# A change to a kernel

A Trainium2 kernel in Tile for eight cores. Each change is traced through the code before it is run; then its result is given, and at the end why.

## The inputs

From the reference program:

~~~python
D_MODEL = 1024
BATCH = 1
SEQ = 256
DEPTH = 2
CTX_LEN = 256
GRID_W = 64
GLA_HEADS = 4
GLA_KEY = D_MODEL // 2
GLA_VAL = D_MODEL
GLA_DK = GLA_KEY // GLA_HEADS
GLA_DV = GLA_VAL // GLA_HEADS
GLA_GATE_RANK = 16
GLA_TAU = 16.0
GLA_CHUNK = 64
MLA_HEADS = D_MODEL // 128
MLA_Q_RANK = 3 * D_MODEL // 8
MLA_KV_RANK = D_MODEL // 4
MLA_NOPE = 128
MLA_ROPE = 64
MLA_V = 128
MLA_SCALE = (MLA_NOPE + MLA_ROPE) ** -0.5
ROPE_F = MLA_ROPE // 4
ROPE_BASE = 10000.0
Q_BLOCK = 128
CONV_CH = D_MODEL
CONV_WIDTH = 31
D_FF = 128 * ((8 * D_MODEL // 3 + 127) // 128)
FFN_CONV_WIDTH = 3
DN_ALPHA = (2.0 * DEPTH) ** 0.25
DN_BETA = (8.0 * DEPTH) ** -0.25
NORM_EPS = 1e-6
IN_SPLITS = (GLA_KEY, GLA_KEY, GLA_VAL, GLA_VAL, GLA_GATE_RANK, GLA_GATE_RANK,
             MLA_Q_RANK, MLA_KV_RANK, MLA_ROPE, 2 * CONV_CH, 3 * D_MODEL)
N_IN = sum(IN_SPLITS)
kernel_name = 'hybrid_gla_mla_conformer_dit_trunk'
~~~

The reference program's inputs, by name, type and shape, before any split over the cores:

~~~text
x: bfloat16 [1, 256, 1024]
c: bfloat16 [1, 1024]
ctx: bfloat16 [1, 256, 1024]
c_ctx: bfloat16 [1024]
w_ada: bfloat16 [2, 1024, 6144]
b_ada: bfloat16 [2, 6144]
w_in: bfloat16 [2, 1024, 8928]
b_in: bfloat16 [2, 8928]
gla_wa_f: bfloat16 [2, 16, 512]
gla_ba_f: bfloat16 [2, 512]
gla_wa_b: bfloat16 [2, 16, 512]
gla_ba_b: bfloat16 [2, 512]
gla_norm_g: bfloat16 [2, 1024]
gla_wo: bfloat16 [2, 1024, 1024]
mla_q_norm: bfloat16 [2, 384]
mla_kv_norm: bfloat16 [2, 256]
mla_wuq: bfloat16 [2, 384, 1536]
mla_wukv: bfloat16 [2, 256, 2048]
mla_wo: bfloat16 [2, 1024, 1024]
conv_dw: bfloat16 [2, 31, 1024]
conv_db: bfloat16 [2, 1024]
conv_ln_g: bfloat16 [2, 1024]
conv_ln_b: bfloat16 [2, 1024]
conv_wo: bfloat16 [2, 1024, 1024]
w_out: bfloat16 [2, 1024, 1024]
ln1_g: bfloat16 [2, 1024]
ln1_b: bfloat16 [2, 1024]
ffn_wup: bfloat16 [2, 1024, 5632]
ffn_dw: bfloat16 [2, 3, 5632]
ffn_db: bfloat16 [2, 5632]
ffn_wdown: bfloat16 [2, 2816, 1024]
ln2_g: bfloat16 [2, 1024]
ln2_b: bfloat16 [2, 1024]
~~~

## The kernel

This version passes the check below. Parts that the changes do not touch are left out, as marked.

~~~python
from contextlib import contextmanager
import numpy as np
import ml_dtypes
import concourse.bass as bass
import concourse.tile as tile
from concourse import mybir
BF = mybir.dt.bfloat16
F32 = mybir.dt.float32
I32 = mybir.dt.int32
I16 = mybir.dt.int16
U8 = mybir.dt.uint8
F16 = mybir.dt.float16
AF = mybir.ActivationFunctionType
ALU = mybir.AluOpType
AX = mybir.AxisListType
GROUPS = [list(range(8))]
L = 2
ALPHA = (2.0 * L) ** 0.25
EPS = 1e-6
MLA_SCALE = (128 + 64) ** -0.5
NLV = 7
OQ, OK, OV, OR = 0, 512, 1024, 2048
OGATE, OLAT, OKR, OCA, OCG, OMG = 3072, 3104, 3744, 3808, 4832, 5856
R_LN1G, R_LN1B, R_LN2G, R_LN2B, R_CLG, R_CLB = 0, 8, 16, 24, 32, 40
R_GN, R_CDB, R_DW, R_FDB, R_FDW, R_MB = 48, 49, 50, 81, 87, 105
# ... lines 26 to 41 left out
def _level_masks():
# ... lines 43 to 45 left out
    s = np.arange(128)
    for lv in range(NLV):
        half = 64 >> lv
        for t in range(128):
            b = (t // (2 * half)) * 2 * half + half
            lo, hi = b - half, b + half
            if t < b:
                mf[(s > t) & (s < b), lv, t] = 1
                mb[(s >= t) & (s < b), lv, t] = 1
                sel[t, lv, b:hi] = 1
            else:
                mb[(s >= b) & (s < t), lv, t] = 1
                mf[(s >= b) & (s <= t), lv, t] = 1
                sel[t, lv, lo:b] = 1
    sel[s, NLV, s] = 1
    sm = np.zeros((128, 5, 128), np.float32)
# ... lines 62 to 69 left out
def _rope_tables():
# ... lines 71 to 73 left out
    col = np.tile(np.arange(64, dtype=np.float32), 4)
# ... lines 75 to 83 left out
class K:
    def __init__(self, tc, ins, outs, pools):
        self.tc, self.nc, self.ins, self.out = tc, tc.nc, ins, outs[0]
        self.cp, self.wp, self.ap, self.pp = pools
        self.pid = self.nc.sync.partition_id()
        self.pida = self.nc.scalar.partition_id()
        self.Wl = {}
    def dbg(self, n, a):
        pass
    def ps(self, tag="a", dt=F32, shape=(128, 512)):
        bufs = {"a": 4, "b": 2, "s": 2}[tag]
        return self.pp.tile(list(shape), dt, name=f"ps{tag}", tag=f"ps{tag}", bufs=bufs)
    def t(self, shape, dt, name, bufs=1, tag=None):
        return self.sp.tile(list(shape), dt, name=name, tag=tag or name, bufs=bufs)
    def tp(self, shape, dt, name, tag=None):
        return self.ap.tile(list(shape), dt, name=name, tag=tag or name, bufs=1)
    def tw(self, shape, dt, name, tag):
        return self.wp.tile(list(shape), dt, name=name, tag=tag, bufs=1)
    @contextmanager
    def stage(self, name):
        with self.tc.tile_pool(name=name, bufs=1, reuse_waits="tile") as sp:
            self.sp = sp
            yield
    def ld(self, out, in_, eng=None):
        (eng or self.nc.sync).dma_start(out=out, in_=in_)
    def ldk(self, out, src, split=1):
        n = out.shape[2] // split
        for k in range(out.shape[1]):
            for q in range(split):
                self.nc.sync.dma_start(out=out[:, k, q * n : (q + 1) * n], in_=src[:, k, q * n : (q + 1) * n])
    def hold(self, t, after):
        if after is not None:
            d = t[0:1]
            while len(d.shape) > 2:
                d = d[:, 0]
            self.nc.gpsimd.tensor_copy(out=d[:, 0:1], in_=after)
    def in_order(self):
        return self.tc.manual_schedule(engines={mybir.EngineType.SP})
    def a2a(self, dst, src):
        with self.tc.collective(replica_groups=GROUPS, shared_outs=[dst], sems=1) as cc:
            (r,) = cc.sems
            inc = cc.remote_dma_broadcast_einops(dst, src, remote_sem=r, rearrange="R p S f -> S p R f")
            cc.wait_inc(r, inc, acquire=[dst])
    def ag(self, dst, src):
        with self.tc.collective(replica_groups=GROUPS, shared_outs=[dst], sems=1) as cc:
            (r,) = cc.sems
            inc = cc.remote_dma_broadcast_einops(dst, src, remote_sem=r, repeat="R p f -> S p R f")
            cc.wait_inc(r, inc, acquire=[dst])
    def rsqrt_steps(self, x, n, nm, its=2):
# ... lines 133 to 144 left out
    def run(self, g):
        while True:
            try:
                next(g)
            except StopIteration as e:
                return e.value
    def rsqrt(self, *args):
        return self.run(self.rsqrt_steps(*args))
    def turns(self, gs):
        gs = list(gs)
        while gs:
            for g in list(gs):
                try:
                    next(g)
                except StopIteration:
                    gs.remove(g)
    def consts(self):
# ... lines 162 to 165 left out
        def const(name, arr, dt):
            d = nc.inline_tensor(arr, name="cst_" + name)
            t = cp.tile(list(arr.shape), dt, name="c_" + name)
            return d, t
# ... lines 170 to 180 left out
        ro = cp.tile([64, 2, 32], F32, name="c_ropeo")
        c["ropeo"], c["cto"], c["sto"] = ro, ro[:, 0], ro[:, 1]
        self.idh = cp.tile([128, 128], F16, name="idh")
        self.one1 = cp.tile([128, 128], BF, name="one1")
        nc.vector.memset(self.one1[:], 1.0)
        self.oneN = cp.tile([128, 128], BF, name="oneN")
        nc.vector.memset(self.oneN[:], 1.0 / 1024.0)
        self.oneR = cp.tile([1, 128], BF, name="oneR")
        nc.vector.memset(self.oneR[:], 1.0)
    def ldc(self, name, eng=None):
        d, t = self.cd[name]
        self.ld(t[:], d[:], eng)
    def win(self, l, off, n, name, eng=None, after=None):
        t = self.wp.tile([128, 8, n], BF, name=name, tag=name)
        self.hold(t, after)
        self.ld(t[:], self.ins["w_in"][l, :, bass.ds(off, n)].rearrange("(k p) c -> p k c", p=128), eng)
        return t
    def load_ba(self, l, eng):
        ins, pid = self.ins, (self.pida if eng is self.nc.scalar else self.pid)
        pr = self.wp.tile([6, 128], BF, name="pr3", tag="pr3")
        self.ld(pr[0:2, :], ins["b_ada"][l, bass.ds(pid * 256, 256)].rearrange("(r c) -> r c", c=128), eng)
        self.ld(pr[2:6, :], ins["b_ada"][l, bass.ds(pid * 512 + 2048, 512)].rearrange("(r c) -> r c", c=128), eng)
        self.pr3 = pr
    def turn3(self, l):
        nc = self.nc
        pt = self.ps("s", BF, (128, 6))
        nc.tensor.transpose(pt[:], self.pr3[:], self.c["idn"][0:6, 0:6])
        self.pc3 = self.tp([128, 6], F32, f"pct{l}")
        nc.vector.tensor_copy(out=self.pc3[:], in_=pt[:])
    def load_rows2(self, l, eng, me=None):
        ins, pid, nc = self.ins, (self.pida if eng is self.nc.scalar else self.pid), self.nc
        pr = self.wp.tile([32, 128], BF, name="pr2", tag="pr2")
        (me or nc.gpsimd).memset(pr[:], 0.0)
        b = ins["b_in"]
        def rows(r, n, src, c0=0, w=128):
            self.ld(pr[r : r + n, c0 : c0 + w], src, eng)
# ... lines 217 to 233 left out
        pc = self.tp([128, 32], F32, f"pcs{l}")
# ... lines 235 to 242 left out
    def load_rows(self, l, me=None):
        ins, pid, nc = self.ins, self.pid, self.nc
        pr = self.wp.tile([128, 128], BF, name="pr", tag="pr")
        (me or nc.gpsimd).memset(pr[:], 0.0)
        def rows(r, n, src):
            self.ld(pr[r : r + n, :], src)
        rows(R_DW, 31, ins["conv_dw"][l])
        rows(R_CDB, 1, ins["conv_db"][l].unsqueeze(0))
        rows(R_GN, 1, ins["gla_norm_g"][l].unsqueeze(0))
# ... lines 252 to 260 left out
    def turn(self, l):
        nc, pr = self.nc, self.pr
        pt = self.ps("s", BF, (128, 128))
        nc.tensor.transpose(pt[:], pr[:], self.c["idn"][:])
        pc = self.tp([128, 128], F32, f"pc{l}")
        nc.vector.tensor_copy(out=pc[:], in_=pt[:])
        self.pc = pc
    def load_ada(self, l, part, after=None):
        w = self.ins["w_ada"]
        if part == 0:
            self.ada = self.tw([128, 8, 768], BF, "ada", "w_out" if l == 0 else "conv_wo")
            self.hold(self.ada, after)
            self.ld(self.ada[:, :, 0:256], w[l, :, bass.ds(self.pid * 256, 256)].rearrange("(k p) c -> p k c", p=128))
        else:
            self.ldk(self.ada[:, :, 256:768], w[l, :, bass.ds(self.pid * 512 + 2048, 512)].rearrange("(k p) c -> p k c", p=128))
    def load_t1(self, l, after=None):
        t1 = self.tw([128, 8, 736], BF, "w_t1", "gla_wo")
        self.hold(t1, after)
        self.ldk(t1[:], self.ins["w_in"][l, :, OGATE : OGATE + 736].rearrange("(k p) c -> p k c", p=128))
        self.Wl[l] = {"t1": t1}
    def load_win(self, l, after=None):
        pid, ins, wp, W = self.pid, self.ins, self.wp, self.Wl[l]
# ... lines 283 to 286 left out
        wa = wp.tile([128, 256], BF, name="wa", tag="wa")
# ... lines 288 to 291 left out
        ba = wp.tile([128, 128], BF, name="ba", tag="ba")
        self.ld(ba[:], ins["b_in"][l, bass.ds(pid * 128 + OV, 128)].unsqueeze(0).broadcast_to([128, 128]))
        W["wa"], W["ba"] = wa, ba
    def load_win2(self, l):
        pid, W = self.pid, self.Wl[l]
        W["a"] = self.win(l, pid * 128 + OCA, 128, "w_a")
        W["g"] = self.win(l, pid * 128 + OCG, 128, "w_g")
    def load_win3(self, l):
        pid, W, wp, ins = self.pid, self.Wl[l], self.wp, self.ins
        wukv = wp.tile([128, 2, 256], BF, name="wukv", tag="wukv")
        self.ld(wukv[:], ins["mla_wukv"][l].rearrange("(k p) c -> p k c", p=128))
        wuq = wp.tile([128, 3, 192], BF, name="wuq", tag="wuq")
        self.ld(wuq[:], ins["mla_wuq"][l].rearrange("(k p) c -> p k c", p=128))
        W["uq"], W["ukv"] = wuq, wukv
    def load_win4(self, l):
        pid, W = self.pid, self.Wl[l]
        W["r"] = self.win(l, pid * 128 + OR, 128, "w_r")
        W["ma"] = self.win(l, pid * 128 + OMG, 128, "w_ma")
        W["mc"] = self.win(l, pid * 128 + OMG + 2048, 128, "w_mc")
    def load_wo(self, l, nm, after=None):
        t = self.wp.tile([128, 8, 1024], BF, name=nm, tag=nm)
        self.hold(t, after)
        self.ldk(t[:], self.ins[nm][l].rearrange("(k p) c -> p k c", p=128), 2)
        self.Wl[l][nm] = t
    def load_ffn(self, l, after):
        wu = self.wp.tile([128, 2, 8, 352], BF, name="wup", tag="wup")
        self.hold(wu, after)
        for gv in range(2):
            src = self.ins["ffn_wup"][l, :, bass.ds(self.pid * 352 + gv * 2816, 352)].rearrange("(k p) c -> p k c", p=128)
            for k in range(0, 8, 2):
                self.ld(wu[:, gv, k : k + 2], src[:, k : k + 2])
        wd = self.wp.tile([128, 3, 1024], BF, name="wdn", tag="wdn")
        self.ld(wd[:, 0:2, :], self.ins["ffn_wdown"][l, 0:256].rearrange("(k p) c -> p k c", p=128))
        self.ld(wd[:, 2, :], self.ins["ffn_wdown"][l, 224:352])
        self.Wl[l]["up"], self.Wl[l]["dn"] = wu, wd
    def cond(self):
        nc = self.nc
        cr = self.cp.tile([16, 128], BF, name="cr")
        self.ld(cr[0:8, :], self.ins["c"][0].rearrange("(k c) -> k c", c=128), nc.scalar)
        self.ld(cr[8:16, :], self.ins["c_ctx"].rearrange("(k c) -> k c", c=128), nc.scalar)
        tw = self.tp([128, 16], F32, "cth")
        nc.scalar.activation(out=tw[0:1, 0:1], in_=self.oneR[0:1, 0:1], func=AF.Tanh)
        self.cr = cr
    def cond2(self):
# ... lines 336 to 346 left out
        sc = self.cp.tile([128, 8, 2, 2], F16, name="silu_c")
# ... lines 348 to 351 left out
    def mod_part(self, l, part):
        return self.mod_ag(self.mod_mm(l, part))
# ... lines 354 to 366 left out
    def mod_ag(self, m):
        ms, n, nm = m
        md = self.tp([128, 8, 2 * n], F32, nm)
        self.ag(md[:], ms[:])
        return md[:].rearrange("p R (j s) -> p (R j) s", s=2)
# ... lines 372 to 391 left out
    def bcs(self, ap, s):
        return ap[:, :, s : s + 1].broadcast_to([128, 8, 32])
    def bcf(self, ap, F):
        return ap.unsqueeze(2).broadcast_to([128, 8, F])
    def bct(self, ap, F):
        return ap.unsqueeze(1).broadcast_to([128, 8, F])
    def split(self, hi, lo, x):
        self.nc.scalar.activation(out=hi, in_=x, func=AF.Copy)
        self.nc.vector.tensor_tensor(out=lo, in0=x, in1=hi, op=ALU.subtract)
    def ln_sums(self, z, zb, F, tq):
        nc = self.nc
        zq = self.t([128, 8, F], BF, "ln_zq", tag=tq)
        nc.scalar.activation(out=zq[:], in_=z[:], func=AF.Square)
        ps = self.ps("s", F32, (128, 2 * F))
        for j in range(8):
            nc.tensor.matmul(ps[:, 0:F], self.oneN[:], zb[:, j], start=(j == 0), stop=(j == 7))
        for j in range(8):
            nc.tensor.matmul(ps[:, F : 2 * F], self.oneN[:], zq[:, j], start=(j == 0), stop=(j == 7))
        return ps
# ... lines 411 to 439 left out
        def own(mean):
            v.tensor_tensor(out=zm[:], in0=z[:], in1=self.bct(mean[:], F), op=ALU.subtract)
            yield
            v.tensor_tensor(out=u[:], in0=zm[:], in1=g, op=ALU.mult)
# ... lines 444 to 447 left out
    def own_h(self, t, b, s):
        v = self.nc.vector
        sl = slice(32 * s, 32 * s + 32)
        h = self.hown
        v.tensor_tensor(out=h[:, :, 0, sl], in0=t[:], in1=self.bcs(b, s), op=ALU.add)
        u = self.tp([128, 8, 32], F32, f"hf{s}")
        v.tensor_tensor(out=u[:], in0=self.bcs(b, s), in1=h[:, :, 0, sl], op=ALU.subtract)
        v.tensor_tensor(out=h[:, :, 1, sl], in0=u[:], in1=t[:], op=ALU.add)
    def wo_mm(self, ps, w, x, n):
        for fo in range(8):
            o = ps[:, fo * n : (fo + 1) * n]
            for ft in range(8):
                m = x(ft)
                oo = o if len(m.shape) == 2 else o.rearrange("p (h t) -> p h t", h=m.shape[1])
                self.nc.tensor.matmul(oo, w[:, ft, fo * 128 : (fo + 1) * 128], m, start=(ft == 0), stop=(ft == 7))
    def new_h(self, nm, ns=2):
        self.H = self.tp([128, 2, 8, 256], F16, nm, "H") if nm in ("H0", "H1") else self.t([128, ns, 8, 256], F16, "H2")
        H = self.H
        self.hs = lambda ft, s: H[:, :, ft] if s is None else H[:, s, ft]
        self.ht = lambda ft, i: H[:, i // 2, ft, (i % 2) * 128 : (i % 2) * 128 + 128]
    def gather_h(self, h, s):
        dst = self.H[:, s].rearrange("p k (R t) -> p k R t", R=8)
        with self.tc.collective(replica_groups=GROUPS, shared_outs=[dst], sems=1) as cc:
            (r,) = cc.sems
            inc = cc.remote_dma_broadcast_einops(dst, h, remote_sem=r, repeat="R p k t -> S p k R t")
            cc.wait_inc(r, inc, acquire=[dst])
    def proj(self, w, c0, m, s, tag="a"):
        n = 512 if s is None else 256
        ps = self.ps(tag)
        for k in range(8):
            self.nc.tensor.matmul(ps[:m, :n], w[:, k, c0 : c0 + m], self.hs(k, s), start=(k == 0), stop=(k == 7))
        return ps
    def ag_nat(self, dst, src, ss):
        d = dst[:, :, ss[0] * 256 : (ss[-1] + 1) * 256]
        with self.tc.collective(replica_groups=GROUPS, shared_outs=[d], sems=1) as cc:
            (r,) = cc.sems
            inc = 0
            for i, s in enumerate(ss):
                inc += cc.remote_dma_broadcast_einops(
                    dst[:, :, s * 256 : (s + 1) * 256].rearrange("p k (R t) -> p k R t", R=8), src[:, :, i * 32 : (i + 1) * 32],
                    remote_sem=r, repeat="R p k t -> S p k R t")
            cc.wait_inc(r, inc, acquire=[d])
    def swap(self, dst, src, after, op):
        sv = src.rearrange("p k (a h f) -> p k a h f", h=2, f=16)
        dv = dst.rearrange("p k (a h f) -> p k a h f", h=2, f=16)
        op(dst[0:1, 0, 0:64:16], after)
        for h in range(2):
            for a_ in range(2):
                op(dv[:, :, a_, h], sv[:, :, a_, 1 - h])
    def make_kp(self, l, after):
        kp = self.wp.tile([128, 8, 64], BF, name="w_kp", tag="w_kp")
        self.swap(kp[:], self.Wl[l]["t1"][:, :, 672:736], after, lambda o, i: self.nc.scalar.activation(out=o, in_=i, func=AF.Copy))
        self.Wl[l]["kp"] = kp
    def t1_mm(self, ss):
        hw, F, t0 = self.hown, 32 * len(ss), 32 * ss[0]
        def mm(o, w, n=F):
            for h in range(2):
                for k in range(8):
                    self.nc.tensor.matmul(o, w(k), hw[:, k, h, t0 : t0 + n], start=(k == 0 and h == 0), stop=(k == 7 and h == 1))
        return mm, F
    def latents(self, l, ss, KG):
        nc, W, pc, c = self.nc, self.Wl[l], self.pc2, self.c
# ... lines 510 to 531 left out
        nc, W, pc = self.nc, self.Wl[l], self.pc2
# ... lines 533 to 537 left out
            mm(pl[:, j * F : (j + 1) * F], lambda k: W["t1"][:, k, 32 + j * 128 : 160 + j * 128])
        bc5 = lambda r: pc[:, r : r + 5].unsqueeze(2).broadcast_to([128, 5, F])
        lf = self.t([128, 5, F], F32, "latf" + nm)
        v.tensor_tensor(out=lf[:], in0=pl[:, 0 : 5 * F].rearrange("p (j t) -> p j t", j=5), in1=bc5(R2_LAT), op=ALU.add)
        sq = self.t([128, 5, F], F32, "latq" + nm)
        a.activation(out=sq[:], in_=lf[:], func=AF.Square)
        sh = self.t([128, 2, 5, F], BF, "latqs" + nm, tag="qn" if ss[0] == 0 else "kn")
        sqs = (sh[:, 0], sh[:, 1].bitcast(F16))
        v.tensor_copy(out=sqs[0], in_=sq[:])
        v.tensor_tensor(out=sqs[1], in0=sq[:], in1=sqs[0], op=ALU.subtract)
        pss = self.ps("s", F32, (128, 2, F))
        for g, (j0, j1) in enumerate(((0, 3), (3, 5))):
            for j in range(j0, j1):
                for h in range(2):
                    pe.matmul(pss[:, g], self.one1[:], sqs[h][:, j], start=(j == j0 and h == 0), stop=(j == j1 - 1 and h == 1))
        v.tensor_tensor(out=lf[:], in0=lf[:], in1=bc5(R2_QN), op=ALU.mult)
        ms = self.t([128, 2, F], F32, "latms" + nm)
        v.tensor_scalar(out=ms[:, 0], in0=pss[:, 0], scalar1=1.0 / 384, scalar2=EPS, op0=ALU.mult, op1=ALU.add)
        v.tensor_scalar(out=ms[:, 1], in0=pss[:, 1], scalar1=1.0 / 256, scalar2=EPS, op0=ALU.mult, op1=ALU.add)
        rs = self.rsqrt(ms[:].rearrange("p g t -> p (g t)"), 2 * F, "", 3)
        for g, (j0, j1) in enumerate(((0, 3), (3, 5))):
            v.tensor_tensor(out=lf[:, j0:j1], in0=lf[:, j0:j1], in1=rs[:, g * F : (g + 1) * F].unsqueeze(1).broadcast_to([128, j1 - j0, F]), op=ALU.mult)
        ls = self.t([128, 5, 2, F], F16, "lats" + nm)
        self.split(ls[:, :, 0], ls[:, :, 1], lf[:])
        self.ag_nat(LAT[:].rearrange("p j h t -> p (j h) t"), ls[:].rearrange("p j h t -> p (j h) t"), ss)
    def stage1(self, l):
        self.W = self.Wl[l]
        nc, W, c = self.nc, self.W, self.c
        v, a, pe = nc.vector, nc.scalar, nc.tensor
        last = l == L - 1
        st = 0 if last else None
        n = 256 if last else 512
        ns = 1 if last else 2
        F = 32 * ns
        col = lambda r: pc[:, r : r + 1]
        col2 = lambda r: self.pc2[:, r : r + 1]
        def shard(t):
            return t[:].rearrange("p S (s t) -> p s S t", s=ns)
        def nat(ap):
            return ap.rearrange("p (s S t) -> p s S t", s=ns, S=8)
        KG = self.t([128, 2, 512], F16, "KG")
        LAT = self.t([128, 5, 2, 512], F16, "LAT")
        kT = self.t([128, 512], F16, "kT")
        qT = self.t([128, 512], F16, "qT")
        vt = self.t([128, 4, 128], F16, "vt")
        sp = self.t([128, 4, 256], F16, "sp")
        ET = mybir.EngineType
        def th_():
            return self.t([128, n], F32, "th", bufs=2, tag="th" if last else "E")
        def keys():
            pk = self.proj(W["k"], 0, 128, None)
            v.tensor_scalar(out=kT[:], in0=pk[:], scalar1=col2(R_K), scalar2=None, op0=ALU.add)
        def queries():
            pq = self.proj(W["q"], 0, 128, st)
            v.tensor_scalar(out=qT[:, :n], in0=pq[:, :n], scalar1=col2(R_Q), scalar2=128.0 ** -0.5, op0=ALU.add, op1=ALU.mult)
        def vals():
            pv = self.ps("a")
            for i in range(4):
                for k in range(8):
                    pe.matmul(pv[:, i * 128 : (i + 1) * 128], self.ht(k, i), W["v"][:, k], start=(k == 0), stop=(k == 7))
            v.tensor_tensor(out=vt[:], in0=pv[:].rearrange("p (i d) -> p i d", i=4), in1=W["ba"][:].unsqueeze(1).broadcast_to([128, 4, 128]), op=ALU.add)
        def rates():
            for half in range(2):
                pg = self.ps("b")
                for j in range(2):
                    i = 2 * half + j
                    o = pg[:, j * 256 : (j + 1) * 256]
                    for h in range(2):
                        pe.matmul(o, KG[64:128, h, i * 128 : (i + 1) * 128], W["wa"][64:128, :], start=(h == 0), stop=(h == 1))
                a.activation(out=sp[:, 2 * half : 2 * half + 2, :], in_=pg[:].rearrange("p (j d) -> p j d", j=2), func=AF.Softplus, scale=-1.0)
        def conv_in():
            hc = self.t([128, 2, 286], F16, "hc", tag="latf0")
            pg = self.proj(W["g"], 0, 128, st)
            th = th_()
            gb = self.t([128, 1], F32, "gb")
            v.tensor_scalar(out=gb[:], in0=col2(R_G), scalar1=0.5, scalar2=None, op0=ALU.mult)
            a.activation(out=th[:, :n], in_=pg[:, :n], func=AF.Tanh, scale=0.5, bias=gb[:])
            pa = self.proj(W["a"], 0, 128, st)
            ca = self.t([128, n], F32, "rr", tag="rr" if last else "X7")
            a.activation(out=ca[:, :n], in_=pa[:, :n], func=AF.Identity, bias=col2(R_A))
            v.memset(hc[:, :, 0:15], 0.0)
            v.memset(hc[:, :, 271:286], 0.0)
            v.scalar_tensor_tensor(out=hc[:, :ns, 15:271], in0=th[:, :n].rearrange("p (s t) -> p s t", s=ns), scalar=1.0,
                                   in1=ca[:, :n].rearrange("p (s t) -> p s t", s=ns), op0=ALU.add, op1=ALU.mult)
            return hc
        def gates():
            pr = self.proj(W["r"], 0, 128, st)
            th = th_()
            rb = self.t([128, 1], F32, "rb")
            v.tensor_scalar(out=rb[:], in0=col2(R_R), scalar1=0.5, scalar2=None, op0=ALU.mult)
            gh = self.t([128, 1], F32, "gh")
            v.tensor_scalar(out=gh[:], in0=col(R_GN), scalar1=0.5, scalar2=None, op0=ALU.mult)
            a.activation(out=th[:, :n], in_=pr[:, :n], func=AF.Tanh, scale=0.5, bias=rb[:])
            rr = self.t([128, 512], F16, "rr2")
            v.tensor_scalar(out=rr[:, :n], in0=pr[:, :n], scalar1=col2(R_R), scalar2=gh[:], op0=ALU.add, op1=ALU.mult)
            rg = self.t([128, 8, F], F16, "rg", tag="og")
            for s in range(ns):
                v.scalar_tensor_tensor(out=shard(rg)[:, s], in0=nat(th[:, :n])[:, s], scalar=1.0, in1=nat(rr[:, :n])[:, s], op0=ALU.add, op1=ALU.mult)
            self.rRG = self.tp([128, 8, F], F16, "rRG")
            self.a2a(self.rRG[:], rg[:])
            gs = ("ma", "mc", "mb")
            ng = len(gs)
            mg = self.t([128, 8, ng * F], I16, "mg", tag="Pf")
            mb = self.t([128, 3], F32, "mgb")
            v.tensor_scalar(out=mb[:], in0=self.pc2[:, R_MG : R_MG + 3], scalar1=0.5, scalar2=None, op0=ALU.mult)
            for j, g in enumerate(gs):
                pm = self.proj(W[g], 0, 128, st)
                th = th_()
                a.activation(out=th[:, :n], in_=pm[:, :n], func=AF.Tanh, scale=0.5, bias=mb[:, "abc".index(g[1]) : "abc".index(g[1]) + 1])
                o = mg[:, :, j * F : (j + 1) * F].rearrange("p S (s t) -> p s S t", s=ns)
                if j == 2 and not last:
                    v.tensor_scalar(out=o, in0=nat(th[:, :n]), scalar1=32767.0, scalar2=None, op0=ALU.mult)
                else:
                    v.tensor_scalar(out=o.bitcast(F16), in0=nat(th[:, :n]), scalar1=0.5, scalar2=0.5, op0=ALU.mult, op1=ALU.add)
            self.rMG = self.tp([128, 8, ng * F], I16, f"rMG{l}", "rMG")
            self.a2a(self.rMG[:], mg[:])
            gsl = lambda j: self.rMG[:, :, j * F : (j + 1) * F]
            self.gA, self.gC = (gsl(j).bitcast(F16) for j in range(2))
            self.gB = gsl(2).bitcast(F16) if last else gsl(2)
            self.gBs = [self.gB]
        if last:
            self.latents(l, (0,), KG)
            queries()
            self.latents(l, (1,), KG)
            self.latents2(l, (0, 1), LAT)
            with self.in_order():
                self.load_wo(l, "conv_wo", LAT[0:1, 0, 0, 0:1])
            keys()
            rates()
            pc = self.pc
        else:
            self.latents(l, (0, 1), KG)
            self.latents2(l, (0, 1), LAT)
            keys()
            queries()
            vals()
            rates()
            self.params(l)
            pc = self.pc
            hc = conv_in()
        nt = 2 if last else 4
        KE = self.tw([128, nt, NLV, 128], F16, "KE", "wdn")
        QE = self.tw([128, nt, NLV, 128], F16, "QE", "wup")
        for i in range(nt):
            E = self.t([128, NLV, 2, 128], F16, "E", bufs=2)
            Ef = E[:].rearrange("p l k t -> p (l k t)")
            for l0 in range(0, NLV, 2):
                nl = min(2, NLV - l0)
                pe_ = self.ps("b")
                for q in range(nl):
                    lv = l0 + q
                    o = pe_[:, q * 256 : (q + 1) * 256].rearrange("p (a b d r) -> p a b d r", a=2, d=2, r=64 >> lv)
                    m2 = [c[x][:, lv * 128 : (lv + 1) * 128].rearrange("p (b d r) -> p b d r", d=2, r=64 >> lv) for x in ("mf", "mb")]
                    for dr in range(2):
                        for d in range(2):
                            pe.matmul(o[:, dr ^ d, :, d], sp[:, i, dr * 128 : (dr + 1) * 128], m2[dr][:, :, d], start=True, stop=True)
                a.activation(out=Ef[:, l0 * 256 : (l0 + nl) * 256], in_=pe_[:, : nl * 256], func=AF.Exp)
            tb = lambda x: x[:, i * 128 : (i + 1) * 128].unsqueeze(1).broadcast_to([128, NLV, 128])
            v.tensor_tensor(out=KE[:, i], in0=E[:, :, 0], in1=tb(kT), op=ALU.mult)
            v.tensor_tensor(out=QE[:, i], in0=E[:, :, 1], in1=tb(qT), op=ALU.mult)
        E7 = self.t([128, 2, 512], F16, "E7")
        SX, PX, PI, SI, ON = (c["sm"][:, j] for j in range(5))
        for kq in range(2):
            p7 = self.ps("b")
            for i in range(nt):
                d, m = ((0, SX) if i % 2 == 0 else (1, PX)) if kq == 0 else ((1, SI) if i % 2 == 0 else (0, PI))
                pe.matmul(p7[:, i * 128 : (i + 1) * 128], sp[:, i, d * 128 : (d + 1) * 128], m, start=True, stop=True)
            a.activation(out=E7[:, kq, :n], in_=p7[:, :n], func=AF.Exp)
        K7, Q7 = E7[:, 0], E7[:, 1]
        v.tensor_tensor(out=K7[:, :n], in0=E7[:, 0, :n], in1=kT[:, :n], op=ALU.mult)
        v.tensor_tensor(out=Q7[:, :n], in0=E7[:, 1, :n], in1=qT[:, :n], op=ALU.mult)
        X7 = self.t([128, 2, 2, 256], F16, "X7")
        for kq in range(2):
            px = self.ps("b")
            for d in range(2):
                for i in range(2):
                    o = px[:, d * 256 + i * 128 : d * 256 + (i + 1) * 128]
                    ti = (2 if kq == 0 else 0)
                    sl = lambda j: sp[:, ti + j, d * 128 : (d + 1) * 128]
                    if kq == 0:
                        m, extra = (SX, 1 if i == 0 else None) if d == 0 else (PX, 0 if i == 1 else None)
                    else:
                        m, extra = (PI, 0 if i == 1 else None) if d == 0 else (SI, 1 if i == 0 else None)
                    pe.matmul(o, sl(i), m, start=True, stop=extra is None)
                    if extra is not None:
                        pe.matmul(o, sl(extra), ON, start=False, stop=True)
            a.activation(out=X7[:, kq], in_=px[:].rearrange("p (d t) -> p d t", d=2), func=AF.Exp)
        XK, XQ = X7[:, 0], X7[:, 1]
        v.tensor_tensor(out=XK, in0=X7[:, 0], in1=kT[:, 256:512].unsqueeze(1).broadcast_to([128, 2, 256]), op=ALU.mult)
        v.tensor_tensor(out=XQ, in0=X7[:, 1], in1=qT[:, 0:256].unsqueeze(1).broadcast_to([128, 2, 256]), op=ALU.mult)
        if last:
            hc = conv_in()
            gates()
            with self.in_order():
                self.load_wo(l, "gla_wo", self.rMG[0:1, 0, 0:1])
        pcv = self.ps("a")
        nk = self.ndiag
        for k in range(nk):
            pe.matmul(pcv[:, :n].rearrange("p (s t) -> p s t", s=ns), self.diag[:, k], hc[:, :ns, k : k + 256], start=(k == 0), stop=(k == nk - 1))
        if nk < 31:
            acc = self.t([128, n], F32, "cacc", tag="Pf")
            a3 = acc[:].rearrange("p (s t) -> p s t", s=ns)
            for k in range(nk, 31):
                wk = self.dwf[:, k - nk : k - nk + 1]
                if k == nk:
                    v.tensor_scalar(out=a3, in0=hc[:, :ns, k : k + 256], scalar1=wk, scalar2=None, op0=ALU.mult)
                else:
                    v.scalar_tensor_tensor(out=a3, in0=hc[:, :ns, k : k + 256], scalar=wk, in1=a3, op0=ALU.mult, op1=ALU.add)
        cv = self.t([128, 8, F], F16, "cv", tag="latq0")
        if nk < 31:
            for s in range(ns):
                v.scalar_tensor_tensor(out=shard(cv)[:, s], in0=nat(pcv[:, :n])[:, s], scalar=col(R_CDB), in1=nat(acc[:])[:, s], op0=ALU.add, op1=ALU.add)
        else:
            v.tensor_scalar(out=shard(cv), in0=nat(pcv[:, :n]), scalar1=col(R_CDB), scalar2=None, op0=ALU.add)
        self.rCV = self.tp([128, 8, F], F16, "rCV")
        self.a2a(self.rCV[:], cv[:])
        if last:
            with self.in_order():
                self.load_wo(l, "mla_wo", self.rCV[0:1, 0, 0:1])
            vals()
        with self.tc.manual_schedule(engines={ET.PE, ET.Activation, ET.DVE}):
            if not last:
                gates()
            cln = self.cln = self.conv_ln(l)
            if not last:
                self.load_wo(l, "conv_wo")
                m1 = self.mod_mm(l, 1)
            self.load_wo(l, "w_out")
            ups = self.mla_up(l, LAT, n, last)
            stats = None
            aD = self.t([128, nt, 128], BF, "aD")
            aO = self.t([128, nt, 128], BF, "aO")
            aX = self.t([128, 2, 256], BF, "aX")
            for lv in range(NLV + 1):
                p = self.ps("a")
                for i in range(nt):
                    if lv < NLV:
                        pe.matmul(p[:, i * 128 : (i + 1) * 128], KE[:, i, lv], QE[:, i, lv], start=True, stop=True)
                    else:
                        pe.matmul(p[:, i * 128 : (i + 1) * 128], kT[:, i * 128 : (i + 1) * 128], qT[:, i * 128 : (i + 1) * 128], start=True, stop=True)
                pv_ = p[:, :n].rearrange("p (i t) -> p i t", i=nt)
                if lv == 0:
                    a.activation(out=aD[:], in_=pv_, func=AF.Copy)
                else:
                    if lv == NLV:
                        dg = self.t([128, nt, 128], BF, "dg")
                        a.activation(out=dg[:], in_=pv_, func=AF.Copy, scale=2.0)
                        pv_ = dg[:]
                    v.copy_predicated(out=aD[:], mask=c["sel"][:, lv].unsqueeze(1).broadcast_to([128, nt, 128]), data=pv_)
                next(ups, None)
                if lv == (1 if last else 0):
                    next(cln)
                elif lv > (1 if last else 0):
                    for _ in range(2):
                        if not stats:
                            stats = next(cln)
            p = self.ps("a")
            for i in range(nt):
                o = i ^ 1
                pe.matmul(p[:, i * 128 : (i + 1) * 128], K7[:, i * 128 : (i + 1) * 128], Q7[:, o * 128 : (o + 1) * 128], start=True, stop=True)
            a.activation(out=aO[:], in_=p[:, :n].rearrange("p (i t) -> p i t", i=nt), func=AF.Copy)
            p = self.ps("a")
            for j in range(2):
                for d in range(2):
                    pe.matmul(p[:, j * 256 : (j + 1) * 256], XK[:, d, j * 128 : (j + 1) * 128], XQ[:, d], start=(d == 0), stop=(d == 1))
            a.activation(out=aX[:], in_=p[:].rearrange("p (j t) -> p j t", j=2), func=AF.Copy)
            for _ in ups:
                pass
            while not stats:
                stats = next(cln)
            m = self.mla(l, KG, n, ns, F, last)
            next(m)
            og = self.t([128, 8, F], BF, "og")
            po = self.ps("a")
            for j in range(2):
                pe.matmul(po[:, 0:256], vt[:, 2 + j], aX[:, j], start=(j == 0), stop=False)
            for i in range(2):
                o = po[:, i * 128 : (i + 1) * 128]
                pe.matmul(o, vt[:, i], aD[:, i], start=False, stop=False)
                pe.matmul(o, vt[:, 1 - i], aO[:, 1 - i], start=False, stop=(i == 1))
            if not last:
                for i in range(2, 4):
                    o = po[:, i * 128 : (i + 1) * 128]
                    pe.matmul(o, vt[:, i], aD[:, i], start=True, stop=False)
                    pe.matmul(o, vt[:, i ^ 1], aO[:, i ^ 1], start=False, stop=True)
            v.tensor_copy(out=shard(og), in_=nat(po[:, :n]))
            self.rOG = self.tp([128, 8, F], BF, "rOG")
            self.a2a(self.rOG[:], og[:])
            if not last:
                with self.in_order():
                    self.load_ffn(l, None)
                    self.load_ba(1, nc.sync)
                    self.load_rows2(1, nc.sync, v)
                    self.load_rows(1, v)
                m1 = self.mod_ag(m1)
            for _ in m:
                pass
            if not last:
                self.mods(l, 1, m1)
                self.gBs = [self.tp([128, 8, 32], F32, f"gb{s}", f"aff{s}")[:] for s in range(2)]
                for s in range(2):
                    v.tensor_scalar(out=self.gBs[s], in0=self.gB[:, :, s * 32 : s * 32 + 32],
                                    scalar1=0.5 / 32767.0, scalar2=0.5, op0=ALU.mult, op1=ALU.add)
    def gla_norm(self, l):
        nc = self.nc
        v = nc.vector
        F = 32 if l == L - 1 else 64
        og = self.rOG
        oq = self.t([128, 8, F], BF, "oq", tag="aX")
        nc.scalar.activation(out=oq[:], in_=og[:], func=AF.Square)
        orr = self.t([128, 8, F], F32, "orr", tag="X7")
        nc.gpsimd.tensor_tensor(out=orr[:], in0=og[:], in1=self.rRG[:], op=ALU.mult)
        pss = self.ps("s", F32, (128, 4 * F))
        for h in range(4):
            for j in range(2):
                nc.tensor.matmul(pss[:, h * F : (h + 1) * F], self.one1[:], oq[:, 2 * h + j], start=(j == 0), stop=(j == 1))
        yield
        msq = self.t([128, 4 * F], F32, "msq", tag="aO")
        v.tensor_scalar(out=msq[:], in0=pss[:], scalar1=1.0 / 256, scalar2=EPS, op0=ALU.mult, op1=ALU.add)
        yield
        rs = yield from self.rsqrt_steps(msq[:], 4 * F, "")
        self.yg = self.tp([128, 8, F], F16, "yg")
        v.tensor_tensor(out=self.yg[:].rearrange("p (h j) f -> p h j f", j=2), in0=orr[:].rearrange("p (h j) f -> p h j f", j=2),
                        in1=rs[:].rearrange("p (h f) -> p h f", h=4).unsqueeze(2).broadcast_to([128, 4, 2, F]), op=ALU.mult)
    def conv_ln(self, l):
        nc, pc = self.nc, self.pc
        v, a = nc.vector, nc.scalar
        F = 32 if l == L - 1 else 64
        ps = self.ln_sums(self.rCV, self.rCV, F, "latq0")
        n = self.t([128, 8, F], F32, "cln", bufs=2, tag="E")
        e = v if l == L - 1 else nc.gpsimd
        def own(mean):
            e.tensor_tensor(out=n[:], in0=self.rCV[:], in1=self.bct(mean[:], F), op=ALU.subtract)
            yield
            e.tensor_tensor(out=n[:], in0=n[:], in1=self.bcf(pc[:, R_CLG : R_CLG + 8], F), op=ALU.mult)
        yield
        rs = yield from self.ln_stats(self.rCV, ps, F, "", own)
        if e is v:
            yield "stats"
        e.tensor_tensor(out=n[:], in0=n[:], in1=self.bct(rs[:], F), op=ALU.mult)
        e.tensor_tensor(out=n[:], in0=n[:], in1=self.bcf(pc[:, R_CLB : R_CLB + 8], F), op=ALU.add)
        if e is not v:
            yield "stats"
        th = self.t([128, 8, F], F32, "cth2", bufs=2, tag="E")
        a.activation(out=th[:], in_=n[:], func=AF.Tanh, scale=0.5)
        yield "tanh"
        self.cs = self.tp([128, 8, F], F16, "cs")
        v.scalar_tensor_tensor(out=self.cs[:], in0=th[:], scalar=1.0, in1=n[:], op0=ALU.add, op1=ALU.mult)
    def params(self, l):
        self.turn(l)
        self.mk_diag(l, self.nc.vector)
    def mk_diag(self, l, eng):
        t = self.diagt if l == 0 else self.tw([128, 39, 128], BF, "diag", "w_out")
        self.diag = t[:, 0:31]
        if l == L - 1:
            self.Wl[l]["mb"] = t[:, 31:39]
            self.ld(t[:, 31:39], self.ins["w_in"][l, :, bass.ds(self.pid * 128 + OMG + 1024, 128)].rearrange("(k p) c -> p k c", p=128))
        dwh = self.t([128, 31], BF, "dwh")
        if l != 0:
            self.hold(dwh, self.H[0:1, 1, 0, 0:1])
        self.nc.vector.tensor_scalar(out=dwh[:], in0=self.pc[:, R_DW : R_DW + 31], scalar1=0.5, scalar2=None, op0=ALU.mult)
        self.ndiag = 31 if l == L - 1 else 24
        if self.ndiag < 31:
            self.dwf = self.t([128, 31 - self.ndiag], F32, "dwf")
            self.nc.vector.tensor_scalar(out=self.dwf[:], in0=self.pc[:, R_DW + self.ndiag : R_DW + 31], scalar1=0.5, scalar2=None, op0=ALU.mult)
        for k0 in range(0, self.ndiag, 4):
            nk = min(4, self.ndiag - k0)
            eng.tensor_tensor(out=self.diag[:, k0 : k0 + nk], in0=self.c["idn"][:].unsqueeze(1).broadcast_to([128, nk, 128]),
                                         in1=dwh[:, k0 : k0 + nk].unsqueeze(2).broadcast_to([128, nk, 128]), op=ALU.mult)
    def mla_up(self, l, lat, n, last):
        nc, W, c = self.nc, self.W, self.c
        v, a, pe = nc.vector, nc.scalar, nc.tensor
        uq, ukv = W["uq"], W["ukv"]
        tl = lambda nm, shape, **k: self.t(shape, F16, nm, **k)
        uqs = self.wp.tile([128, 3, 64], BF, name="wuqs", tag="wuqs")
        self.swap(uqs[:], uq[:, :, 128:192], lat[0:1, 0, 0, 0:4], lambda o, i: nc.gpsimd.tensor_copy(out=o, in_=i))
        def up(p, w, j0, j1, nn):
            for j in range(j0, j1):
                for h in range(2):
                    pe.matmul(p, w(j - j0), lat[:, j, h, :nn], start=(j == j0 and h == 0), stop=(j == j1 - 1 and h == 1))
        pk = self.ps("a")
        up(pk[:], lambda j: ukv[:, j, 0:128], 3, 5, 512)
        kn = tl("kn", [128, 2, 512])
        self.split(kn[:, 0], kn[:, 1], pk[:])
        yield
        pq = self.ps("a")
        up(pq[:, :n], lambda j: uq[:, j, 0:128], 0, 3, n)
        qn = tl("qn", [128, 2, 512])
        self.split(qn[:, 0, :n], qn[:, 1, :n], pq[:, :n])
        yield
        pq = self.ps("a")
        up(pq[:64, :n], lambda j: uq[:, j, 128:192], 0, 3, n)
        qf = self.t([64, 512], F32, "qrf")
        v.tensor_tensor(out=qf[:, 0:256], in0=pq[:64, 0:256], in1=c["ct"], op=ALU.mult)
        if not last:
            a.activation(out=qf[:, 256:512], in_=pq[:64, 256:512], func=AF.Copy)
        yield
        pp = self.ps("a")
        up(pp[:64, :256], lambda j: uqs[:, j], 0, 3, 256)
        r2 = self.t([64, 256], F32, "rp2", tag="latq0")
        v.tensor_tensor(out=r2[:], in0=pp[:64, 0:256], in1=c["st"], op=ALU.mult)
        v.tensor_tensor(out=qf[:, 0:256], in0=qf[:, 0:256], in1=r2[:], op=ALU.add)
        qr = tl("qr", [64, 2, 512])
        self.split(qr[:, 0, :n], qr[:, 1, :n], qf[:, :n])
        yield
        pv = self.ps("a")
        for i in range(4):
            for j in range(2):
                for h in range(2):
                    pe.matmul(pv[:, i * 128 : (i + 1) * 128], lat[:, 3 + j, h, i * 128 : (i + 1) * 128], ukv[:, j, 128:256],
                              start=(j == 0 and h == 0), stop=(j == 1 and h == 1))
        vm = tl("vm", [128, 2, 512])
        if last:
            a.activation(out=vm[:, 0], in_=pv[:], func=AF.Copy)
        else:
            self.split(vm[:, 0], vm[:, 1], pv[:])
        self.mqkv = (qn, qr, kn, vm)
    def mla(self, l, KG, n, ns, F, last):
        nc = self.nc
        v, a, pe = nc.vector, nc.scalar, nc.tensor
        qn, qr, kn, vm = self.mqkv
        nh = 1 if last else 2
        st = self.t([128, 4, 4], F32, "smx")
        P = [self.t([128, 2, 512], F16, "P0")] + ([] if last else [self.t([128, 2, 256], F16, "P1", tag="dg")])
        prs = ((0, 0), (0, 1), (1, 0))
        g = self.gla_norm(l)
        self.rOM, pS, ptp, PT = [], {}, {}, {}
        k0, w = (0, 256), (512, 256)
        qt = [(s, i) for s in range(ns) for i in range(2)]
        def scores(s, i):
            p = pS[s, i] = self.ps("a")
            q0 = s * 256 + i * 128
            for x, (hq, hk) in enumerate(prs):
                pe.matmul(p[:, : w[s]], qn[:, hq, q0 : q0 + 128], kn[:, hk, k0[s] : 512], start=(x == 0), stop=False)
            for x, (hq, hk) in enumerate(prs):
                pe.matmul(p[:, : w[s]], qr[:, hq, q0 : q0 + 128], KG[0:64, hk, k0[s] : 512], start=False, stop=(x == 2))
        def top(s, i):
            x = st[:, 2 * s + i]
            v.reduce_max(out=x[:, 0:1], in_=pS[s, i][:, : w[s]], axis=AX.X)
            v.tensor_scalar(out=x[:, 1:2], in0=x[:, 0:1], scalar1=-MLA_SCALE, scalar2=None, op0=ALU.mult)
            a.activation(out=P[s][:, i], in_=pS[s, i][:, : w[s]], func=AF.Exp, scale=MLA_SCALE, bias=x[:, 1:2], accum_out=x[:, 2:3])
        def norm(s, i):
            x = st[:, 2 * s + i]
            v.reciprocal(out=x[:, 3:4], in_=x[:, 2:3])
            v.tensor_scalar(out=P[s][:, i], in0=P[s][:, i], scalar1=x[:, 3:4], scalar2=None, op0=ALU.mult)
        def turn(s):
            nk = w[s] // 128
            PT[s] = self.t([128, nk, 256], F16, f"PT{s}")
            pt = [self.ps("s", F16, (128, 2, 256)) for _ in range(nk // 2)]
            for i in range(2):
                for kt in range(nk):
                    pe.transpose(pt[kt // 2][:, kt % 2, i * 128 : (i + 1) * 128], P[s][:, i, kt * 128 : (kt + 1) * 128], self.idh[:])
            for h in range(nk // 2):
                if h == 0:
                    v.tensor_copy(out=PT[s][:, 0:2], in_=pt[h][:])
                else:
                    a.activation(out=PT[s][:, 2:4], in_=pt[h][:], func=AF.Copy)
        def values(s):
            po = self.ps("a")
            nk = w[s] // 128
            for kt in range(nk):
                for h in range(nh):
                    pe.matmul(po[:, 0:256], vm[:, h, (2 * s + kt) * 128 : (2 * s + kt + 1) * 128], PT[s][:, kt],
                              start=(kt == 0 and h == 0), stop=(kt == nk - 1 and h == nh - 1))
            pn = po[:, 0:256].rearrange("p (S t) -> p S t", S=8)
            om = self.t([128, 8, nh, 32], F16, f"om{s}")
            if last:
                a.activation(out=om[:, :, 0], in_=pn, func=AF.Copy)
            else:
                self.split(om[:, :, 0], om[:, :, 1], pn)
            r = self.tp([128, 8, nh, 32], F16, f"rOM{s}")
            self.a2a(r[:].rearrange("p S h f -> p S (h f)"), om[:].rearrange("p S h f -> p S (h f)"))
            self.rOM.append(r)
        scores(*qt[0])
        yield
        for q in qt[1:]:
            scores(*q)
        def more(k):
            for _ in range(k):
                next(g)
        next(self.cln)
        if last:
            more(1)
            next(self.cln, None)
            self.wo_conv(l)
        top(0, 0)
        if last:
            more(2)
        top(0, 1)
        if last:
            more(3)
        norm(0, 0)
        if last:
            more(2)
        norm(0, 1)
        if last:
            for _ in g:
                pass
        else:
            top(1, 0)
            top(1, 1)
            next(self.cln, None)
            norm(1, 0)
            norm(1, 1)
        for s in range(ns):
            turn(s)
        if not last:
            more(5)
        values(0)
        if not last:
            more(2)
            values(1)
        for _ in g:
            pass
        if not last:
            self.wo_conv(l)
        self.pgo = self.ps("a")
        self.wo_mm(self.pgo, self.W["gla_wo"], lambda ft: self.yg[:, ft], F)
    def wo_conv(self, l):
        F = 32 if l == L - 1 else 64
        self.pco = self.ps("a")
        self.wo_mm(self.pco, self.W["conv_wo"], lambda ft: self.cs[:, ft], F)
    def merge_outer(self, l):
        v, W = self.nc.vector, self.Wl[l]
        F = 32 if l == L - 1 else 64
        v8 = lambda ps: ps[:, : 8 * F].rearrange("p (k f) -> p k f", k=8)
        pg, pv = self.pgo, self.pco
        self.mo = m = self.t([128, 8, F], F32, "mo")
        v.tensor_tensor(out=m[:], in0=v8(pg), in1=self.gA, op=ALU.mult)
        m2 = self.t([128, 8, F], F32, "mo2")
        v.scalar_tensor_tensor(out=m2[:], in0=v8(pv), scalar=0.5, in1=self.gC, op0=ALU.mult, op1=ALU.mult)
        v.tensor_tensor(out=m[:], in0=m[:], in1=m2[:], op=ALU.add)
    def stage2(self, l, s, x1):
        W = self.W = self.Wl[l]
        nc, pc = self.nc, self.pc
        v = nc.vector
        F, nh, nm = 32, 1 if l == L - 1 else 2, str(s)
        sl = slice(32 * s, 32 * s + 32)
        v8 = lambda ps, n: ps[:, : 8 * n].rearrange("p (k f) -> p k f", k=8)
        pm = self.ps("a")
        self.wo_mm(pm, W["mla_wo"], lambda ft: self.rOM[s][:, ft], nh * F)
        yield
        m3 = self.t([128, 8, F], F32, "mm" + nm)
        if nh == 1:
            v.tensor_tensor(out=m3[:], in0=v8(pm, F), in1=self.gBs[s], op=ALU.mult)
            mb = self.t([128, 8, 1, F], BF, "mbf" + nm)
            v.tensor_tensor(out=mb[:, :, 0], in0=self.mo[:], in1=m3[:], op=ALU.add)
        else:
            self.add2(m3[:], pm, F)
            v.tensor_tensor(out=m3[:], in0=m3[:], in1=self.gBs[s], op=ALU.mult)
            m = self.t([128, 8, F], F32, "m" + nm)
            v.tensor_tensor(out=m[:], in0=self.mo[:, :, sl], in1=m3[:], op=ALU.add)
            mb = self.t([128, 8, 2, F], BF, "mbf" + nm)
            v.tensor_copy(out=mb[:, :, 0], in_=m[:])
            v.tensor_tensor(out=mb[:, :, 1], in0=m[:], in1=mb[:, :, 0], op=ALU.subtract)
        yield
        py = self.ps("a")
        self.wo_mm(py, W["w_out"], lambda ft: mb[:, ft], nh * F)
        yield
        z = self.t([128, 8, F], F32, "z" + nm)
        if nh == 1:
            v.tensor_tensor(out=z[:], in0=v8(py, F), in1=self.bcs(self.gate1, s), op=ALU.mult)
        else:
            self.add2(z[:], py, F)
# ... lines 1102 to 1112 left out
    def add2(self, out, ps, F):
        p = ps[:, : 16 * F].rearrange("p (k h f) -> p k h f", k=8, h=2)
        t = self.t([128, 8, F], F32, "add2", bufs=2)
        self.nc.scalar.activation(out=t[:], in_=p[:, :, 1], func=AF.Copy)
        self.nc.vector.tensor_tensor(out=out, in0=p[:, :, 0], in1=t[:], op=ALU.add)
    def affine_p(self, out, n, pc, rg, rb, F):
        p = self.nc.gpsimd
        p.tensor_tensor(out=out, in0=n[1][:], in1=self.bcf(pc[:, rg : rg + 8], F), op=ALU.mult)
        p.tensor_tensor(out=out, in0=out, in1=self.bct(n[2][:], F), op=ALU.mult)
        p.tensor_tensor(out=out, in0=out, in1=self.bcf(pc[:, rb : rb + 8], F), op=ALU.add)
    def ffn_diag(self):
        nc, pc = self.nc, self.pc
        hb = self.t([128, 24], F32, "ffn_b")
        nc.scalar.activation(out=hb[:], in_=pc[:, R_FDB : R_FDB + 24], func=AF.Copy, scale=0.5)
        fd = self.t([128, 18, 128], BF, "ffn_d")
        for i in range(18):
            c = pc[:, R_FDW + i : R_FDW + i + 1] if i % 2 == 0 else hb[:, 6 + i : 7 + i]
            nc.scalar.activation(out=fd[:, i], in_=self.c["idn"][:], func=AF.Copy, scale=c)
        self.ffn_b, self.ffn_d = hb, fd
        self.ups = [[self.t([128, 258], F16, f"up{gv}{i}") for i in range(3)] for gv in range(2)]
        for up in sum(self.ups, []):
            nc.gpsimd.memset(up[:, 0:258:257], 0.0)
    def stage3(self, l, s):
        W = self.W = self.Wl[l]
        nc, pc = self.nc, self.pc
# ... lines 1138 to 1178 left out
    def stage3b(self, s, x1, yr, gate2, g):
        v, F, nm = self.nc.vector, 32, str(s)
        pz = self.ps("s")
        for r in range(8):
            self.nc.tensor.matmul(pz[:, : 8 * F], self.c["idn"][:], yr[:, r], start=(r == 0), stop=(r == 7))
        z = self.t([128, 8, F], F32, "z" + nm)
        v.tensor_tensor(out=z[:], in0=pz[:, : 8 * F].rearrange("p (k f) -> p k f", k=8), in1=self.bcs(gate2, s), op=ALU.mult)
        v.scalar_tensor_tensor(out=z[:], in0=x1[:], scalar=ALPHA, in1=z[:], op0=ALU.mult, op1=ALU.add)
        return (yield from self.ln(z, F, nm, g))
    def bridge_mod(self):
        v, pc = self.nc.vector, self.pc
        bc = lambda r: pc[:, r : r + 8].unsqueeze(2).broadcast_to([128, 8, 2])
        g = self.tp([128, 8, 2], F32, "brg")
        b = self.tp([128, 8, 2], F32, "brb")
        v.tensor_tensor(out=g[:], in0=self.scale1[:], in1=bc(R_LN2G), op=ALU.mult)
        v.tensor_tensor(out=b[:], in0=self.scale1[:], in1=bc(R_LN2B), op=ALU.mult)
        v.tensor_tensor(out=b[:], in0=b[:], in1=self.shift1, op=ALU.add)
        self.brmod = (g, b)
    def bridge(self, n, s):
        sl = slice(32 * s, 32 * s + 32)
        self.own_h(n[0], self.brmod[1], s)
        self.gather_h(self.hown[:, :, 0, sl], s)
    def finish(self, n):
        nc, v, pc = self.nc, self.nc.vector, self.pc
# ... lines 1203 to 1218 left out
    def build(self):
        nc, ins = self.nc, self.ins
# ... lines 1221 to 1225 left out
        self.perm = self.cp.tile([64, 64], BF, name="perm")
# ... lines 1227 to 1231 left out
        x0 = self.wp.tile([64, 1024], BF, name="x0", tag="w_ma")
# ... lines 1233 to 1272 left out
        with self.stage("s2a"):
# ... lines 1274 to 1280 left out
            ET = mybir.EngineType
# ... lines 1282 to 1337 left out
def kernel(tc, ins, outs):
    with tc.sbuf_pool(name="cp", bufs=1) as cp, tc.sbuf_pool(name="wp", bufs=1) as wp, \
            tc.sbuf_pool(name="ap", bufs=1) as ap, tc.psum_pool(name="pp", bufs=1) as pp:
        with tc.block(schedule_with_timeline_sim=True):
            K(tc, ins, outs, (cp, wp, ap, pp)).build()
~~~

## The check

Each version is built for the chip and then run in the instruction-level simulator with its race detector on. The run must end, and the outputs must be finite and agree with the reference within bounds. A version can fail by a data race, a semaphore race, a deadlock, NaN or inf, wrong values, a read of memory that it has not written, or a refusal by the build. The simulator fills memory that was never written with NaN and refuses most reads of bytes that still belong to an earlier tile. Tile gives a tile its slot at its first write; tiles of one tag take their slots in the order in which the code first writes them, while other ready work may be reordered; a deadlock over slots is found when the kernel is built.

## Change 1, to the kernel above

~~~diff
--- before.py
+++ after.py
@@ -735,7 +735,7 @@
         for k in range(nk):
             pe.matmul(pcv[:, :n].rearrange("p (s t) -> p s t", s=ns), self.diag[:, k], hc[:, :ns, k : k + 256], start=(k == 0), stop=(k == nk - 1))
         if nk < 31:
-            acc = self.t([128, n], F32, "cacc", tag="Pf")
+            acc = self.t([128, n], F32, "cacc", tag="cacc" if last else "Pf")
             a3 = acc[:].rearrange("p (s t) -> p s t", s=ns)
             for k in range(nk, 31):
                 wk = self.dwf[:, k - nk : k - nk + 1]
@@ -896,9 +896,9 @@
         if l != 0:
             self.hold(dwh, self.H[0:1, 1, 0, 0:1])
         self.nc.vector.tensor_scalar(out=dwh[:], in0=self.pc[:, R_DW : R_DW + 31], scalar1=0.5, scalar2=None, op0=ALU.mult)
-        self.ndiag = 31 if l == L - 1 else 24
+        self.ndiag = 24
         if self.ndiag < 31:
-            self.dwf = self.t([128, 31 - self.ndiag], F32, "dwf")
+            self.dwf = self.t([128, 31 - self.ndiag], F32, f"dwf{l}")
             self.nc.vector.tensor_scalar(out=self.dwf[:], in0=self.pc[:, R_DW + self.ndiag : R_DW + 31], scalar1=0.5, scalar2=None, op0=ALU.mult)
         for k0 in range(0, self.ndiag, 4):
             nk = min(4, self.ndiag - k0)
~~~

### Trace

1. Hunks, in order.
 - Hunk one, `stage1`: for the last layer `acc` takes its own tag `"cacc"` instead of `"Pf"`. Layer 0 keeps `"Pf"`.
 - Hunk two, `mk_diag`: `self.ndiag` becomes 24 for both layers, so `nk < 31` now also holds for l=1. `dwf` is renamed `f"dwf{l}"`, and its tag follows the name.
 - Touched: `diag`, `dwf1`, `cacc`, `hc`, `cv`, and one psum "a" tile. No semaphore is written by hand.

2. `mk_diag` for l=1. `range(0, 24, 4)` gives k0 = 0, 4, ..., 20, each with nk = 4, so blocks 0 to 23 are written. `self.diag = t[:, 0:31]` leaves blocks 24 to 30 unwritten. Does anything read them? `nk = self.ndiag` is 24, and the matmul loop reads `self.diag[:, k]` for k = 0..23. The stop flag falls on k = 23, so the group is closed. `mb` sits in `t[:, 31:39]`, filled by its own DMA, and does not overlap. The unwritten bytes stay unread.

3. `dwf1`: shape [128, 7] F32, written by `tensor_scalar` from `self.pc[:, R_DW + 24 : R_DW + 31]`, columns 74 to 80 of the 128. `R_CDB` is 49 and `R_DW` is 50, so these are taps 24 to 30. The 0.5 factor matches `dwh`. The source is the F32 `pc` tile from `turn`, already read for `dwh`.

4. Tap loop with n=256, ns=1. `acc` is [128, 256] and `a3` is [128, 1, 256].
 - k=24: `wk = self.dwf[:, 0:1]`, `hc[:, :1, 24:280]`, written by `tensor_scalar`, so the first write covers all of `acc`.
 - k=27: column 3, `hc` 27 to 282, added in place.
 - k=30: column 6, `hc[:, :1, 30:286]`, which ends exactly at the width 286.
 All of `hc` is written for s=0: `0:15` and `271:286` by memset, `15:271` by the product. The in-place operand has the same pattern as the output, element for element. Each instruction also reads the previous one's `acc` on VectorE; the Trainium skill warns that its drain does not protect such a read, but these are ordinary tile accesses outside a critical section, so Tile's tracked dependencies supply the waits.

5. `cv` in the last layer now takes the `nk < 31` branch. `shard(cv)[:, 0]` is [128, 8, 32]; `nat(pcv[:, :256])[:, 0]` and `nat(acc[:])[:, 0]` are [128, 8, 32] too. One input is PSUM and the other SBUF, and the Trainium skill allows VectorE one PSUM tensor input. The scalar `col(R_CDB)` is F32 [128, 1]. The output is F16 in SBUF. The sum is 24 taps in PSUM, 7 in F32, plus bias: the same 31 taps, the last seven with weights not rounded to bf16. Values stay within the old error.

6. Tags. Could `cacc` block a slot? It has one tile in that stage, first written once, read last by `cv`. The older choice `"Pf"` holds `mg` in the last layer, sent by `a2a` earlier in `gates()`; the new tag avoids any wait on that exchange. `cv` keeps `latq0`, as before. No cycle appears.

7. Space. The addition is 1024 bytes for `cacc` plus a padded `dwf1`. The total cannot be formed because much of the pool is elided. Relative to layer 0's stage, the last one lacks `P1`, `PT1`, `om1`, and half of `aD`, `aO` and `Pf`, while it adds `th` and `rr`. A refusal is not shown by any printed size.

8. Lifetime of `dwf1`. `self.t` takes it from the current `self.sp`. Unlike `dwh`, which dies inside `mk_diag`, `dwf1` is read much later in `stage1`. Is `mk_diag(1, ...)` called inside the stage pool that also holds `stage1(1)`? The last branch of `stage1` does not call `params`, so the call lies in `build`, which is left out. The `hold` on `self.H[0:1, 1, 0, 0:1]` places it after the tile that is then `self.H` exists, which fits a call near the start of that stage. This remains open; no printed line puts it in a pool that closes.

9. Engine neighbours. The seven new VectorE taps stand before the `a2a` of `rCV` and before the manual-schedule block, so no manually fixed order is disturbed. They delay `cv` only.

10. Weighing. Shapes, taps, bounds, operand placement and dependencies close. The riskiest new access is `self.dwf[:, k - nk : k - nk + 1]` in the last layer: its write in `mk_diag` precedes it, while its pool's lifetime rests on an unprinted call. With no printed fault, the forecast is a pass, with that lifetime and space as the residual doubts.

Verdict before the run: it passes the check (chance of passing: 77 in 100).

### Result

The version deadlocked.

~~~text
concourse.bass_interp.DeadlockException: Deadlock detected!
Tile w_out_3181 (needed by I-3182, InstDMACopy from kernel.py::113) is waiting for a slot of tag 'w_out' (without tag= or offset=, a tile's tag is its name) of pool 'wp' (bufs=1); all of that tag's slots are held by diag_2052.
Tile psa_2981 (needed by I-2982, InstMatmult from kernel.py::478) is waiting for a slot of tag 'psa' (without tag= or offset=, a tile's tag is its name) of pool 'pp' (bufs=4); all of that tag's slots are held by psa_2635, psa_2689, psa_2835, psa_2968.
If the tiles on a line above must be live at the same time, raise bufs= for their tag or give some of them another tag.
Core 0, ins I-2561, BassTilePoolBoundary (release boundary of pool s2a) from kernel.py::104 deadlocked waiting for instruction I-3112, InstTensorScalarPtr from kernel.py::745 to complete in instruction I-2561
Core 0, ins I-2561, BassTilePoolBoundary (release boundary of pool s2a) from kernel.py::104 deadlocked waiting for instruction I-3114, InstTensorScalarPtr from kernel.py::745 to complete in instruction I-2561
Core 0, ins I-2561, BassTilePoolBoundary (release boundary of pool s2a) from kernel.py::104 deadlocked waiting for instruction I-3110, InstTensorScalarPtr from kernel.py::743 to complete in instruction I-2561
Core 0, ins I-2561, BassTilePoolBoundary (release boundary of pool s2a) from kernel.py::104 deadlocked waiting for instruction I-4336, BassTileRelease from test.py::544 to start in instruction I-2561
Core 0, ins I-2562, BassTilePo
~~~

## Trying a fix

Step 8 asked about the lifetime of `dwf1` but left it open. The message settles it: the release boundary of pool s2a, I-2561, waits for I-3110 at line 743 and for I-3112 and I-3114 at line 745. These are the taps, whose `wk` slices `self.dwf`. `acc` and `hc` belong to the later stage, so only `dwf1` ties the taps to s2a: `self.t` took it from `self.sp`, then s2a. The taps need `stage1` tiles, which likely wait for bytes of s2a. The `w_out` slot held by diag_2052 and the four `psa` slots are then consequences. The message is cut after I-2562. Setting `self.ndiag` to 24 made `dwf` cross the stages. The weights need a pool outlasting s2a; `self.tp` supplies it with the write still beside `dwh`, which dies inside `mk_diag`.

~~~diff
--- before.py
+++ after.py
@@ -899,5 +899,5 @@
         self.ndiag = 24
         if self.ndiag < 31:
-            self.dwf = self.t([128, 31 - self.ndiag], F32, f"dwf{l}")
+            self.dwf = self.tp([128, 31 - self.ndiag], F32, f"dwf{l}", "dwf")
             self.nc.vector.tensor_scalar(out=self.dwf[:], in0=self.pc[:, R_DW + self.ndiag : R_DW + 31], scalar1=0.5, scalar2=None, op0=ALU.mult)
         for k0 in range(0, self.ndiag, 4):
~~~

With `dwf` in `ap`, no tap touches a tile of s2a, so its boundary can complete before `stage1` of the last layer. Both layers share tag `dwf`: the layer 1 write waits only for the taps of layer 0, which come earlier. The slot holds 28 bytes per partition before padding. Remaining risks are that small permanent addition, the 1024 bytes of `cacc` in a stage whose total is not printed, and a second slot wait hidden by the first. Chance of passing: 77 in 100.

The patched version passed the check.

The run confirms that moving `dwf` to `ap` through `self.tp` ends the deadlock, and that space and `cacc` cause no refusal; the patched version was not run on a chip. It does not show which `stage1` tiles waited for `s2a`, a guess at left-out lines. The patch cures the fault for the check, keeps all of the change and gives up one small permanent slot. Writing `dwf1` from `self.pc` just before the taps in `stage1` is another place.

## Why change 1 failed

The release boundary of a stage pool waits for the last use of its tiles, even a use that the code makes after the pool's block. `stage` opens a pool for the length of its block, and `self.t` allocates from whatever `self.sp` is current; the message shows the boundary of `s2a` waiting for the taps, and the only tile of that pool that they read is `dwf1`.

At `ndiag` 31 for the last layer no `dwf` existed there. `dwh` dies inside `mk_diag` and `diag` comes from `wp`, so nothing left that call in a stage pool. In layer 0, `params` runs inside `stage1`.

On a chip. The build stops while the instructions are being ordered, so no program exists and nothing reaches a chip.

The trace in hindsight. Step 8 asked the right question and left it open, saying that the place of the `hold` "fits a call near the start of that stage". That was assumed. Its closing words, "no printed line puts it in a pool that closes", are false: `self.t` takes every tile from `self.sp`, and `stage` closes that pool. Open was only which stage.

The printed code leaned towards an earlier one: `stage1`'s last branch takes `pc = self.pc` without `self.params(l)`; the only printed stage is `with self.stage("s2a")`; and before the change `mk_diag` for l=1 put its long-lived results in `wp` through `self.tw` and only `dwh` in `self.t`. `dwf1` was the first stage-pool tile to leave `mk_diag` for l=1.

Step 6's "No cycle appears" is false: it examined `cacc` and `cv` and never `dwf1`, though step 8 names its lifetime. Step 7 counts bytes and has no bearing on the message. Step 9's "They delay `cv` only" is false: the boundary of `s2a` waited for the taps too.

Step 10 named the lifetime as the risk and still forecast a pass. Its claim that the dependencies close is false, because the release of `s2a` depended on the taps. The tap, bounds and operand counts of steps 2 to 5 stand, and the patched version keeps them.

To carry over. When a change makes a helper leave a stage-pool tile for a later reader, check which `with self.stage(...)` is open at the helper's call for each layer, and whether the reader runs before that pool closes.
